# A change to a kernel

A Trainium2 kernel in raw Bass. Each change is traced through the code before it is run; then its result is given, and at the end why.

## The inputs

From the reference program:

~~~python
D_MODEL = 1024
BATCH = 1
SEQ = 512
DEPTH = 2
SSM_WIDTH = D_MODEL // 2
SSM_GROUP = 16
SSM_GROUPS = SSM_WIDTH // SSM_GROUP
SSM_STATE = 64
POOL_WIDTH = D_MODEL // 2
POOL_WINDOWS = (2, 4, 8, 16)
POOL_GROUP = POOL_WIDTH // len(POOL_WINDOWS)
HEAD_DIM = 64
N_HEADS = (D_MODEL // 2) // HEAD_DIM
N_KV_HEADS = 2
GQA_GROUP = N_HEADS // N_KV_HEADS
ATTN_WIDTH = N_HEADS * HEAD_DIM
KV_WIDTH = N_KV_HEADS * HEAD_DIM
BRANCH_WIDTH = D_MODEL // 2
N_BRANCH = 3
CMP_BLOCK = 32
CMP_STRIDE = 16
CMP_HIDDEN = 256
SEL_BLOCK = 64
SEL_TOP = 16
WINDOW = 512
Q_BLOCK = 64
ROPE_THETA = 10000.0
FF_HIDDEN = -(-8 * D_MODEL // (3 * 256)) * 256
DEEPNORM_ALPHA = (2 * DEPTH) ** 0.25
DEEPNORM_BETA = (8 * DEPTH) ** -0.25
LN_EPS = 1e-5
NEG = -1e30
IN_SIZES = (SSM_WIDTH, POOL_WIDTH, ATTN_WIDTH) + (KV_WIDTH,) * 6 + (3 * N_HEADS, N_BRANCH * D_MODEL)
IN_WIDTH = sum(IN_SIZES)
IN_OFFSETS = tuple(sum(IN_SIZES[:i + 1]) for i in range(len(IN_SIZES) - 1))
~~~

The reference program's inputs, by name, type and shape:

~~~text
x: float32 [1, 512, 1024]
positions: int32 [1, 512]
w_in: float32 [2, 1024, 5400]
ssm_a_re: float32 [2, 32, 64]
ssm_a_im: float32 [2, 32, 64]
ssm_log_dt: float32 [2, 32]
ssm_b_re: float32 [2, 32, 64, 16]
ssm_b_im: float32 [2, 32, 64, 16]
ssm_c_re: float32 [2, 32, 16, 64]
ssm_c_im: float32 [2, 32, 16, 64]
ssm_d: float32 [2, 512]
ssm_w_glu: float32 [2, 512, 1024]
pool_w: float32 [2, 4, 128, 128]
pool_scale: float32 [2, 512]
cmp_pos: float32 [2, 2, 32, 64]
cmp_w1: float32 [2, 2, 2048, 256]
cmp_b1: float32 [2, 2, 256]
cmp_w2: float32 [2, 2, 256, 64]
w_branch: float32 [2, 3, 512, 1024]
w_out: float32 [2, 1024, 1024]
ln_g: float32 [2, 2, 1024]
ln_b: float32 [2, 2, 1024]
ffn_w_in: float32 [2, 1024, 5632]
ffn_w_out: float32 [2, 2816, 1024]
~~~

## The kernel

This version passes the check below. Parts that the changes do not touch are left out, as marked.

~~~python
import math
from contextlib import ExitStack
import numpy as np
import concourse.bass as bass
from concourse import mybir
D, S, L, P = 1024, 512, 2, 128
KD = D // P
FF = 2816
KF = FF // P
HD, CH, NCMP, CSTR = 64, 256, 31, 16
NP = 32
SG, SC, SN = 32, 16, 64
TAP, NCH = 8, S // 8
GP = SG // 2
ALPHA = (2 * L) ** 0.25
EPS = 1e-5
NEG = -1e30
SCALE = HD ** -0.5
GELU_A, GELU_B = 0.044715, math.sqrt(2.0 / math.pi)
MAGIC = 12582912.0
TWO_PI_1 = 6.28125
# ... lines 22 to 28 stand in the diff
OB2 = OB1 + 4 * NB1
OGL = OB2 + 4 * NB2
OAT = OB1 + 12
OC = OGL + NGL
OO = OC + 2 * NC
# ... lines 34 to 42 stand in the diff
               ("cim", GP * SC), ("psc", 4), ("b1", 4), ("wpool", 4 * P), ("wg", KD * 32),
               ("w2", 4 * HD), ("pos", 2 * SC), ("dsk", SG)):
    SM[_n] = (_at, _at + _w)
    _at += _w
NSM = _at
# ... lines 48 to 52 left out
NCN = _at
def build_program(nc, wstream, w1s, smalls, norms, normrows, consts, xin, xtok, pos, out):
# ... lines 55 to 58 left out
    ds = bass.ds
    ADD, SUB, MUL, MAX, MIN = ALU.add, ALU.subtract, ALU.mult, ALU.max, ALU.min
    scr_u = nc.dram_tensor("scratch_u", (4, SC, 8, TAP, NCH), f32).ap()
    scr_x = nc.dram_tensor("scratch_x", (P, 4, D), f32).ap()
    scr_k = nc.dram_tensor("scratch_k", (4, SC, 8, 2 * P), f32).ap()
    base = -(-nc.sbuf_base // 32) * 32
    used = {}
    def place(name, at, shape, dt=f32):
        n = 1
        for d in shape[1:]:
            n *= d
        used[name] = (at, at + n)
        return nc.alloc_sbuf_tensor_at(name, shape, dt, offset=base + 4 * at)
# ... lines 72 to 81 left out
    top[0] += KD * S
    xh = own("xh", [P, KD, S], f32r)
    xl = own("xl", [P, KD, S], f32r)
    raw = own("raw", [P, 2, 1024])
    whi = own("whi", [P, 2, 1024], f32r)
# ... lines 87 to 94 stand in the diff
    xt = place("xt", xf_at, [P, 4, D])
    w1 = place("w1", big_at, [P, 2, 16 * CH])
    nsh = place("nsh", big_at + 8192, [P, 4, S], f32r)
    nsl = place("nsl", big_at + 10240, [P, 4, S], f32r)
    plh = place("plh", xf_at, [P, 4, S], f32r)
# ... lines 100 to 103 left out
    ys_at = top[0]
# ... lines 105 to 115 left out
    cn = own("cn", [P, NCN])
# ... lines 117 to 119 left out
    tiny = own("tiny", [P, 64])
# ... lines 121 to 123 left out
    sm = own("sm", [P, NSM])
    pa = place("pa", big_at + 8192, [P, 10, S])
    at = big_at + 8192 + 10 * S
# ... lines 127 to 138 left out
    at = big_at + 17408
# ... lines 140 to 147 left out
    at = big_at + 4096
# ... lines 149 to 153 left out
    at = xf_at
# ... lines 155 to 159 left out
    at = big_at + 8192
# ... lines 161 to 172 left out
    skip = place("skip", ys_at + 1024, [SC, SG, SC])
    at = ys_at
# ... lines 175 to 184 left out
    at = big_at + 12288
# ... lines 186 to 215 left out
    tg2 = place("tg2", big_at + 20480, [P, 2, S])
    xg = place("xg", big_at + 16384, [P, 4, D])
    gain_rows = place("gain_rows", kv_at, [P, D])
    shift_rows = place("shift_rows", used["toep"][0], [P, D])
    lnst = place("lnst", kv_at + 1024, [P, 4, 2, 6])
# ... lines 221 to 229 stand in the diff
        def sem(name):
            return ctx.enter_context(nc.semaphore(name))
        raw_loaded = [sem("raw_loaded_even"), sem("raw_loaded_odd")]
        hi_ready, lo_ready, slab_done = sem("hi_ready"), sem("lo_ready"), sem("slab_done")
        act_out_freed, dve_out_freed = sem("act_out_freed"), sem("dve_out_freed")
        x_in = [sem("x_in_%d" % g) for g in range(4)]
        x_hi, x_ready = sem("x_hi"), sem("x_ready")
        consts_in, small_head_in, small_in = sem("consts_in"), sem("small_head_in"), sem("small_in")
        w1_in = [sem("w1_keys_in"), sem("w1_values_in")]
        rope_arg, rope_done = sem("rope_arg"), sem("rope_done")
        toep_zero = sem("toep_zero")
        qgate_psum, qgate_copied, qgate_tok, qgate_tanh = (sem(n) for n in ("qgate_psum", "qgate_copied", "qgate_tok", "qgate_tanh"))
        k_shifted, krot_done = [sem("k_rope_shifted"), sem("k_cmp_shifted")], sem("krot_done")
        vtok_psum, vtok_ready = sem("vtok_psum"), sem("vtok_ready")
# ... lines 244 to 255 left out
        mats_ready = [mats_even_ready, sem("mats_odd_ready")]
        vmat_ready = sem("vmat_ready")
        toep_in = [sem("toep_in_even"), sem("toep_in_odd")]
        x_state_psum, x_state_taken, h_ready, y_psum, y8_ready, yt_psum, yfm_in = (sem(n) for n in ("x_state_psum", "x_state_taken", "h_ready", "y_psum", "y8_ready", "yt_psum", "yfm_in"))
        ygelu_ready, ys_hi, ys_ready = sem("ygelu_ready"), sem("ys_hi"), sem("ys_ready")
        qrot_psum, q_shifted, q_ready = sem("qrot_psum"), sem("q_shifted"), sem("q_ready")
        keys_split, keys_moved = sem("keys_split"), sem("keys_moved")
        cs_psum, cs_taken, cs_shift, cs_exp, cs_ready, cs_tpsum, cs_tready = (
            sem(n) for n in ("cs_psum", "cs_taken", "cs_shift", "cs_exp", "cs_ready", "cs_tpsum", "cs_tready"))
        s_psum, s_max, s_exp, s_ratio, p_first, p_second, s_tpsum, pt_first, pt_second, o_psum, o_hi, o_ready = (
            sem(n) for n in ("s_psum", "s_max", "s_exp", "s_ratio", "p_first", "p_second", "s_tpsum", "pt_first", "pt_second", "o_psum", "o_hi", "o_ready"))
        pool_ready, mix_psum, mix_hi_ready, mix_ready = sem("pool_ready"), sem("mix_psum"), sem("mix_hi_ready"), sem("mix_ready")
        glu_tanh, glu_raw, glu_hi, glu_ready = sem("glu_tanh"), sem("glu_raw"), sem("glu_hi"), sem("glu_ready")
# ... lines 269 to 275 stand in the diff
        block = ctx.enter_context(nc.Block())
        def tile_bank(fh, t):
# ... lines 278 to 285 stand in the diff
            return buf[:, 2 * g:2 * g + 2, 2 * P * half:2 * P * half + 2 * P].rearrange("p m (t j) -> p m t j", j=P)
        def b1_bank(i):
            return (0, 4, 0, 2, 4, 0, 2, 4, 0, 2, 0)[i]
        def unit_part(j, u):
            if j == 3 or u < 2:
# ... lines 291 to 321 left out
            shape = list(v.shape)
            shape[axis] = n
            return v.to_broadcast(shape)
        @block.sync
        def _(sp):
# ... lines 327 to 341 stand in the diff
                        for t in (2 * c - 4, 2 * c - 3):
                            sp.dma_start(scr_x[:, t, :], xt[:, t, :]).then_inc(x_stored, 16)
                    if c == 3:
                        sp.wait_ge(slab_done, l * NSLAB + 4)
# ... lines 346 to 354 stand in the diff
                else:
                    sp.wait_ge(x_ready, 2 * L * 8 + g // 2 + 1)
                cols = slice(2 * P * g, 2 * P * g + 2 * P)
                sp.dma_start(out[:, 0:2, cols], xt[:, 0:2, cols]).then_inc(out_done, 16)
            for t in (2, 3):
                sp.wait_ge(ln_x, (2 * L - 1) * 8 + t + 1)
                sp.dma_start(out[:, t, 0:S], xt[:, t, 0:S]).then_inc(out_done, 16)
                sp.wait_ge(x_ready, 2 * L * 8 + t + 1)
                sp.dma_start(out[:, t, S:], xt[:, t, S:]).then_inc(out_done, 16)
            sp.wait_ge(out_done, 128)
        @block.gpsimd
        def _(pool):
# ... lines 367 to 386 left out
            def tt(o, a, b, op):
                return pool.tensor_tensor(o, a, b, op)
# ... lines 389 to 398 left out
            for l in range(L):
# ... lines 400 to 408 left out
                for w in (1, 2, 4):
                    lo, n = slice(1, w + 1), slice(w + 1, 2 * w + 1)
# ... lines 411 to 455 left out
        def _(pe):
# ... lines 457 to 464 left out
            def x_slab(h, c, bank, freed, o):
                pe.wait_ge(lo_ready, h * 2 + (c + 3))
                pe.wait_ge(freed, o)
                products(bank, c % 2, [(k, k) for k in range(KD)], xh, xl).then_inc(slab_done, 1)
            def x_quarter(n, half, g, x_before):
                cols = slice(2 * P * half, 2 * P * half + 2 * P)
                dst = ps[:, 4 + n % 2, cols]
                pe.wait_ge(x_ready, x_before + 4 * half + g + 1)
                for k in (2 * g, 2 * g + 1):
                    opens = k == 0 and half == 0
# ... lines 475 to 492 left out
            def token_products(seed, high, low, fh, t, k0, hi, lo, last, parts=(0, 1)):
                dst = ps[:, tile_bank(fh, t), :]
# ... lines 495 to 511 left out
            def turn_tile(t):
                n = 2 * L - 1
                pe.wait_ge(ln_first, n * 2 + t)
                pe.wait_ge(ln_second, n * 4 + t + 1)
                for fh in range(2):
                    for m in range(4):
                        x = pe.transpose(ps[:, tile_bank(fh, t), P * m:P * m + P], xt[:, t, S * fh + P * m:S * fh + P * m + P], ident)
# ... lines 519 to 525 stand in the diff
                        c = at + fh * pairs + s
                        pe.wait_ge(lo_ready, c + 3)
                        if fh == 0:
                            pe.wait_ge(taken, each(s))
                        for t in range(4):
                            m = token_products(n != 2, whi[:, c % 2, :], wlo[:, c % 2, :], fh, t, 2 * s, hi, lo, fh == 0 and s == pairs - 1)
                        m.then_inc(slab_done, 1)
                b = at + 2 * pairs - 1
                ends = ((whi[:, (b - 2) % 2, :], wlo[:, (b - 2) % 2, :]), (whi[:, (b - 1) % 2, :], wlo[:, (b - 1) % 2, :]), (whi_end[:, 0, :], wlo_end[:, 0, :]))
                k = 2 * pairs - 6
                for s in range(3):
                    pe.wait_ge(lo_ready, b - 2 + s + 3)
                    for t in (0, 1):
                        m = token_products(n != 2, ends[s][0], ends[s][1], 1, t, k + 2 * s, hi, lo, s == 2)
                        if s == 2:
                            m.then_inc(t_psum, 1)
                for s in range(3):
                    m = token_products(n != 2, ends[s][0], ends[s][1], 1, 2, k + 2 * s, hi, lo, s == 2)
                m.then_inc(t_psum, 1)
                token_products(n != 2, ends[0][0], ends[0][1], 1, 3, k, hi, lo, False, (0,))
                turn_back(n, 0, rt)
                token_products(n != 2, ends[0][0], ends[0][1], 1, 3, k, hi, lo, False, (1,)).then_inc(slab_done, 1)
                token_products(n != 2, ends[1][0], ends[1][1], 1, 3, k + 2, hi, lo, False).then_inc(slab_done, 1)
                if n == 2 * L - 1:
                    turn_tile(2)
                token_products(n != 2, ends[2][0], ends[2][1], 1, 3, k + 4, hi, lo, True).then_inc(slab_done, 1)
# ... lines 552 to 578 left out
            for l in range(L):
                hl_ = l * (NSLAB // 2)
                ao = l * ACT_OUTS
                do = l * DVE_OUTS
# ... lines 583 to 626 left out
                def s5_kernels(b, j):
# ... lines 628 to 630 left out
                    for q in range(2):
                        for g in range(4):
                            for par in range(2):
                                rows = slice(64 * par, 64 * par + 64)
# ... lines 635 to 651 left out
                def s5_outputs(b, j):
# ... lines 653 to 668 left out
                    for gp in range(4):
                        for q in range(2):
                            for par in range(2):
                                rows = slice(64 * par, 64 * par + 64)
# ... lines 673 to 692 left out
                for i in range(2):
                    for j in range(2):
                        rows = slice(64 * j, 64 * j + 2 * NP)
# ... lines 696 to 751 left out
                def turned(i):
# ... lines 753 to 759 left out
                    for k in range(t + 1):
                        for kv in range(2):
                            bank, at = turned_at(i, kv)
# ... lines 763 to 850 left out
                for c in range(2 * NC):
                    q, pr = c % 5, c // 5
                    first = do + DC + 8 * pr
                    bank = (0, 2, 0, 1, 2)[q]
# ... lines 855 to 857 left out
                    pe.wait_ge(lo_ready, l * NSLAB + OC + c + 3)
                    if q == 0:
                        pe.wait_ge(mg_tanh, l * 4 + pr + 1)
                    else:
                        pe.wait_ge(dve_out_freed, first + {1: 4, 4: 8}[q])
                    if c == 1:
                        pe.wait_ge(glu_ready, l * 4 + 4)
                    hi, lo = {0: (plh, pll), 1: (glh, gll), 4: (nsh, nsl)}[q]
                    products(bank, c % 2, four, hi, lo)
                    products(bank + 1, c % 2, four_up, hi, lo).then_inc(slab_done, 1)
                to_tokens(l * 2, l * NSLAB + OO, KD // 2, mgh, mgl, do + 4 + DF, mg_ready, lambda s: l * 4 + s + 1, xt)
# ... lines 869 to 892 stand in the diff
                b = at + 2 * pairs - 1
                split_end_hi(b, 0, b - 3)
                if not last:
                    split_end_hi(b + 1, 1, b - 3)
            def slab_out(h, c):
                act.wait_ge(slab_done, h * 2 + (c + 3))
# ... lines 899 to 907 left out
            def seeds(fh, tiles=range(4)):
                for t in tiles:
                    act.activation(ps[:, tile_bank(fh, t), :], xt[:, t, S * fh:S * fh + S], ACT.Copy).then_inc(seeded, 1)
# ... lines 911 to 936 left out
            def ln_part(n, next_slab, rt):
                last = n == 2 * L - 1
# ... lines 939 to 961 left out
            for q in range(4):
                part = slice(2 * (q // 2), 2 * (q // 2) + 2), slice(4 * P * (q % 2), 4 * P * (q % 2) + 4 * P)
# ... lines 964 to 970 left out
            for l in range(L):
                hl_ = l * (NSLAB // 2)
# ... lines 973 to 1053 left out
                def load_toep(b, j):
                    act.wait_ge(k_stored, b * 16 + 16)
                    rows = scr_k[j].rearrange("c g x -> (c g) x")
# ... lines 1057 to 1102 left out
                def b1_out(i):
                    n, bank = OB1 + i, 6 if i == 11 else b1_bank(i)
# ... lines 1105 to 1162 left out
                def scale(i):
# ... lines 1164 to 1250 left out
                for c in range(1, NO - 1):
                    split_hi(0, l * NSLAB + OO + c)
                    if c == 1:
                        merged_hi(3)
                    if c == 2 and l == 0:
                        act.wait_ge(dve_out_freed, l * DVE_OUTS + 4 + DF)
# ... lines 1257 to 1284 stand in the diff
        @block.vector
        def _(dve):
            def split_lo(h, c):
                dve.wait_ge(hi_ready, h * 2 + (c + 1))
                dve.tensor_tensor(wlo[:, c % 2, :], raw[:, c % 2, :], whi[:, c % 2, :].bitcast(f32), SUB).then_inc(lo_ready, 1)
            def split_end_lo(c, slot):
                dve.wait_ge(hi_ready, c + 1)
                dve.tensor_tensor(wlo_end[:, slot, :], raw[:, c % 2, :], whi_end[:, slot, :].bitcast(f32), SUB).then_inc(lo_ready, 1)
            def slab_out(h, c):
                dve.wait_ge(slab_done, h * 2 + (c + 3))
            def tt(o, a, b, op):
                return dve.tensor_tensor(o, a, b, op)
# ... lines 1297 to 1372 left out
            def halves(n, half, g, rt, last):
# ... lines 1374 to 1383 left out
                x, hi = token_view(rt if n % 2 else xg, half, g), block_view(xh, half, g)
# ... lines 1385 to 1387 left out
            def ln_part(n, next_slab, rt):
# ... lines 1389 to 1392 left out
                last = n == 2 * L - 1
# ... lines 1394 to 1452 left out
            for l in range(L):
# ... lines 1454 to 1688 left out
                def scale(i):
# ... lines 1690 to 1728 left out
                def pool_sums(k, g):
                    w, src, dst = 1 << k, (upool, pla, plb, pla)[k], (pla, plb, pla, plb)[k]
# ... lines 1731 to 1811 left out
                for c in range(2 * NC):
# ... lines 1813 to 1818 left out
                    if q in (0, 1):
                        dst = (acc, tmp)[q]
# ... lines 1821 to 1823 left out
                        dve.scalar_tensor_tensor(dst[:, :, :].rearrange(flat), gates[:, gate:gate + 2, :].rearrange(flat), 1.0,
                                                 ps[:, 2 * q:2 * q + 2, :].rearrange(flat), ADD, MUL).then_inc(dve_out_freed, 2)
                    if q == 4:
                        slab_out(h, c)
                        dve.wait_ge(mg_tanh, l * 4 + pr + 2)
                        dve.scalar_tensor_tensor(tmp[:, :, :].rearrange(flat), tg2[:, :, :].rearrange(flat), 1.0,
                                                 ps[:, 2:4, :].rearrange(flat), ADD, MUL).then_inc(dve_out_freed, 4)
                    if q in (1, 4):
                        dve.drain()
                        x = tt(acc[:, :, :], acc[:, :, :], tmp[:, :, :], ADD)
# ... lines 1834 to 1845 stand in the diff
                    if not last:
                        split_end_lo(b + 1, 1)
# ... lines 1848 to 1892 stand in the diff
        n = 0
        def put(*parts):
            nonlocal n
            at = 0
            for part in parts:
                stream[l, n, :, at:at + part.shape[1], :] = part
                at += part.shape[1]
            n += 1
        def cols(a):
            return np.arange(a, a + P)
# ... lines 1903 to 1927 left out
        for m in range(0, 8, 2):
            for b in (1, 0):
                put(chunks(br[b], cols(P * m)), chunks(br[b], cols(P * (m + 1))))
            for c in (0, 1):
                put(chunks(w_in[l], cols(gate0 + P * (16 + m + c))))
            put(chunks(br[2], cols(P * m)), chunks(br[2], cols(P * (m + 1))))
        def by_tokens(w):
            rows = w.reshape(-1, 2, P, 2, 4, P).transpose(3, 0, 2, 1, 4, 5)
            for half in rows:
# ... lines 1937 to 1947 stand in the diff
        a, b = SM[name]
        sm[:, :, a:b] = x.reshape(L, P, b - a)
    def by_state(x):
        return np.moveaxis(x.reshape(L, GP, 2 * SN, *x.shape[3:]), 1, 2)
# ... lines 1952 to 1970 left out
    norms = np.zeros((P, L, 32), f)
# ... lines 1972 to 1974 left out
    normrows = np.stack([v["ln_g"][:, 0], v["ln_b"][:, 0]], 1).astype(f)
    xtok = v["x"][0].reshape(4, P, D).transpose(1, 0, 2)
    cn = np.zeros((P, NCN), f)
# ... lines 1978 to 1995 left out
    icnt = np.zeros((4, 16), f)
    for g in range(4):
        icnt[g] = 1.0 / np.minimum(np.arange(16) + 1, 2 << g)
    const("icnt", np.broadcast_to(icnt.reshape(1, 64), (P, 64)))
    inv = np.power(f(10000.0), -np.arange(0, HD, 2, dtype=f) / f(HD)).astype(f)
# ... lines 2001 to 2007 stand in the diff
    from concourse.bass_utils import run_bass_kernel_spmd
    arrays = {k: np.ascontiguousarray(a) for k, a in packed({k: np.asarray(a) for k, a in inputs.items()}).items()}
    nc = bacc.Bacc("TRN2", target_bir_lowering=False, num_devices=1)
    args = {k: nc.dram_tensor(k, a.shape, mybir.dt.from_np(a.dtype), kind="ExternalInput").ap() for k, a in arrays.items()}
    out = nc.dram_tensor("out", (P, 4, D), mybir.dt.float32, kind="ExternalOutput").ap()
# ... lines 2013 to 2016 left out
~~~

## The check

Each version is built for the chip and then run in the instruction-level simulator with its race detector on. The run must end, and the outputs must be finite and agree with the reference within bounds. A version can fail by a data race, a semaphore race, a deadlock, NaN or inf, wrong values, a read of memory that it has not written, or a refusal by the build. The simulator fills memory that was never written with NaN and refuses most reads of bytes that still belong to an earlier tile. The race detector takes semaphore waits and drains, with what follows from them, as order. Queue order serves between TensorE's matmuls and transposes, except in the row-tile case below; on another engine it does not order a compute instruction's write after an earlier compute instruction's read, whatever the distance. It also counts as data races, when nothing orders them, two engines on one PSUM bank and 32-partition quadrant, reads included; two matmuls from different row tiles of one tiling mode into one bank and quadrant; and two Pool instructions in which different Q7 cores both read or both write the same 16 partitions, the cores being counted from each operand's start partition. A wait on an engine's compute instruction covers its earlier compute instructions. Most reads of SBUF or PSUM bytes last written under another tensor's name are refused, padding included.

## Change 1, to the kernel above

~~~diff
--- before.py
+++ after.py
@@ -22,7 +22,9 @@
 TWO_PI_2 = 0.00193500518798828125
 TWO_PI_3 = 2 * math.pi - TWO_PI_1 - TWO_PI_2
 PI_F = 3.1415925
-NA1, NA2, NB1, NB2, NGL, NC, NO, NF, NG = 6, 4, 2, 4, 4, 10, KD, 2 * KF, KF
+NQ = (KF - 2) // 2
+NV = 7 * NQ
+NA1, NA2, NB1, NB2, NGL, NC, NO, NF, NG = 6, 4, 2, 4, 4, 10, KD, 4 + NV, KF
 OA1 = 0
 OA2 = OA1 + NA1
 OB1 = OA2 + NA2
@@ -34,9 +36,12 @@
 OF = OO + NO
 OG = OF + NF
 NSLAB = OG + NG
+NST = NSLAB - NV + 4 * NQ
+QUADS = OF + 4
 ACT_OUTS = OGL
 DGL, DC, DF = 0, 8, 40
-DVE_OUTS = DF + NF
+DVE_OUTS = DF
+FF_OUTS = NQ + 2
 SM = {}
 _at = 0
 for _n, _w in (("are", GP), ("aim", GP), ("ldt", GP), ("bre", GP * SC), ("bim", GP * SC), ("cre", GP * SC),
@@ -87,8 +92,9 @@
     wlo = own("wlo", [P, 2, 1024], f32r)
     big_at = top[0]
     top[0] += 2 * KF * S
-    hh = place("hh", big_at, [P, KF, S], f32r)
-    hl = place("hl", big_at + KF * S, [P, KF, S], f32r)
+    hid_f = place("hid_f", big_at, [P, KF, S])
+    hl = place("hl", big_at, [P, KF, S], f32r)
+    hh = place("hh", big_at + KF * S, [P, KF, S], f32r)
     gates = place("gates", big_at, [P, 16, S])
     whi_end = place("whi_end", big_at, [P, 3, 1024], f32r)
     wlo_end = place("wlo_end", big_at + 3072, [P, 3, 1024], f32r)
@@ -221,9 +227,17 @@
     lnmv = place("lnmv", kv_at + 1024 + 48, [P, 4, 2])
     lnrs = place("lnrs", kv_at + 1024 + 56, [P, 4])
     lnnb = place("lnnb", kv_at + 1024 + 64, [P, 4])
-    ft = place("ft", ys_at, [P, 2, S])
-    fa = place("fa", ys_at + 1024, [P, 2, S])
-    fb = place("fb", ys_at + 2048, [P, 2, S])
+    t_at = [big_at + 11264, big_at + 13312, big_at + 20480, ys_at]
+    tok_f = [place("tok_f%d" % i, t_at[i] + 1024, [P, 4, 256]) for i in range(4)]
+    tok_h = [place("tok_h%d" % i, t_at[i], [P, 4, 256], f32r) for i in range(4)]
+    tok_l = [place("tok_l%d" % i, t_at[i] + 1024, [P, 4, 256], f32r) for i in range(4)]
+    a11 = place("a11", big_at + 15360, [P, 1024])
+    a21 = place("a21", ys_at + 2048, [P, 1024])
+    a_x = [place("a_x0", ys_at + 3072, [P, 1024]), place("a_x1", big_at + 19456, [P, 1024])]
+    wq_h = place("wq_h", big_at + 16384, [P, 1024], f32r)
+    wq_l = place("wq_l", big_at + 17408, [P, 1024], f32r)
+    ft = place("ft", big_at + 18432, [P, S])
+    p5 = place("p5", big_at + 18944, [P, S])
     ctx = ExitStack()
     with ctx:
         ps = ctx.enter_context(nc.psum_tensor("ps", [P, 8, S], f32))
@@ -269,7 +283,11 @@
         mg_tanh, mg_raw, mg_hi, mg_ready = sem("mg_tanh"), sem("mg_raw"), sem("mg_hi"), sem("mg_ready")
         t_psum, ln_var, ln_sd, ln_scalars, ln_first, ln_second, xt_psum, ln_x = (
             sem(n) for n in ("t_psum", "ln_var", "ln_sd", "ln_scalars", "ln_first", "ln_second", "xt_psum", "ln_x"))
-        ff_tanh, ff_raw, ff_hi, ff_ready = sem("ff_tanh"), sem("ff_raw"), sem("ff_hi"), sem("ff_ready")
+        ff_tanh, ff_out = sem("ff_tanh"), sem("ff_out")
+        a11_in, a12_in, a21_in, a22_in = (sem(n) for n in ("a11_in", "a12_in", "a21_in", "a22_in"))
+        w_sums, t_sum, t_hi, t_ready = (sem(n) for n in ("w_sums", "t_sum", "t_hi", "t_ready"))
+        quad_act, quad_added, gated_second = (sem(n) for n in ("quad_act", "quad_added", "gated_second"))
+        hs_hi, hs_ready = sem("hs_hi"), sem("hs_ready")
         x_stored, x_back = sem("x_stored"), sem("x_back")
         rows_in, dressed, seeded = sem("rows_in"), sem("dressed"), sem("seeded")
         out_done = sem("out_done")
@@ -278,8 +296,28 @@
             return 4 + t if fh == 0 else t
         def turned_bank(half, g):
             return (4, 5, 0, 1)[g] if half == 0 else (6, 7, 2, 3)[g]
-        def f_bank(first, c):
-            return (4, 5, 2, 3)[c] if first else c
+        def f_bank(c):
+            return (4, 5, 2, 3)[c]
+        def quad_banks(q):
+            return (6, 7, 4, 5) if q % 2 == 0 else (0, 1, 2, 3)
+        def a22(q):
+            return a_x[q % 2][:, :]
+        def a12(q):
+            return a_x[1 - q % 2][:, :]
+        def quad_weights(q, v):
+            return (a11[:, :], raw[:, 1, :], raw[:, 0, :], a12(q), a21[:, :], raw[:, 1, :], a22(q))[v]
+        def quad_hi(w):
+            return (wq_h[:, :], whi[:, 0, :], whi[:, 1, :])[w % 3]
+        def quad_lo(w):
+            return (wq_l[:, :], wlo[:, 0, :], wlo[:, 1, :])[w % 3]
+        def quad_slab(l, q, v):
+            return l * NSLAB + QUADS + 7 * q + v
+        def first_half(buf, q):
+            return buf[:, 2 * q + 2:2 * q + 4, 0:256]
+        def second_half(buf, q):
+            return buf[:, 2 * q + 2:2 * q + 4, 256:512]
+        def two(x):
+            return x.rearrange("p (f n) -> p f n", f=2)
         def token_view(buf, half, g):
             return buf[:, 2 * half:2 * half + 2, 2 * P * g:2 * P * g + 2 * P].rearrange("p t (m j) -> p m t j", j=P)
         def block_view(buf, half, g):
@@ -327,15 +365,33 @@
             sp.dma_start(raw[:, 0, :], wstream[0, :, :]).then_inc(raw_loaded[0], 16)
             sp.wait_ge(x_hi, 2)
             sp.dma_start(raw[:, 1, :], wstream[1, :, :]).then_inc(raw_loaded[1], 16)
-            def load_slab(n, s):
+            def load_slab(n, s, skipped):
                 sp.wait_ge(lo_ready, n + 3)
-                sp.dma_start(raw[:, s, :], wstream[ds(n + 2, 1), :, :].rearrange("a p n -> p (a n)")).then_inc(raw_loaded[s], 16)
+                sp.dma_start(raw[:, s, :], wstream[ds(n + (2 - skipped), 1), :, :].rearrange("a p n -> p (a n)")).then_inc(raw_loaded[s], 16)
+            def load_quad(l, q):
+                at, done = l * NST + QUADS + 4 * q, 4 * (l * NQ + q)
+                if q == 0:
+                    sp.wait_ge(slab_done, l * NSLAB + OF + 2)
+                else:
+                    sp.wait_ge(w_sums, done - 1)
+                sp.dma_start(a11[:, :], wstream[at, :, :]).then_inc(a11_in, 16)
+                if q:
+                    sp.wait_ge(w_sums, done)
+                sp.dma_start(a22(q), wstream[at + 3, :, :]).then_inc(a22_in, 16)
+                if q:
+                    sp.wait_ge(lo_ready, quad_slab(l, q - 1, 4) + 3)
+                sp.dma_start(a21[:, :], wstream[at + 2, :, :]).then_inc(a21_in, 16)
+                if q:
+                    sp.wait_ge(lo_ready, quad_slab(l, q - 1, 6) + 3)
+                else:
+                    sp.wait_ge(t_sum, l * 4 + 4)
+                sp.dma_start(a12(q), wstream[at + 1, :, :]).then_inc(a12_in, 16)
             def load_w1(l, m):
                 j, part = m // 4, slice(1024 * (m % 4), 1024 * (m % 4) + 1024)
                 sp.dma_start(w1[:, j, part], w1s[l * 2 + j, :, part]).then_inc(w1_in[j], 16)
             for l in range(L):
                 for c in range(8):
-                    load_slab(l * NSLAB + c, c % 2)
+                    load_slab(l * NSLAB + c, c % 2, l * (NSLAB - NST))
                     if c == 2 and l:
                         sp.wait_ge(ln_x, l * 16)
                     if c in (2, 3) and l:
@@ -346,9 +402,19 @@
                     if c in (3, 4, 5, 6):
                         load_w1(l, 2 * c - 6)
                         load_w1(l, 2 * c - 5)
-                with sp.Fori(0, NSLAB // 2 - 4 - (l == L - 1)) as h:
+                with sp.Fori(0, (OF + 2 - 8) // 2) as h:
                     for s in range(2):
-                        load_slab(l * NSLAB + 8 + h * 2 + s, s)
+                        load_slab(l * NSLAB + 8 + h * 2 + s, s, l * (NSLAB - NST))
+                for q in range(NQ):
+                    load_quad(l, q)
+                at = l * NST + QUADS + 4 * NQ
+                sp.wait_ge(w_sums, 4 * (l + 1) * NQ)
+                sp.dma_start(raw[:, 0, :], wstream[at, :, :]).then_inc(raw_loaded[0], 16)
+                sp.wait_ge(lo_ready, quad_slab(l, NQ - 1, 5) + 3)
+                sp.dma_start(raw[:, 1, :], wstream[at + 1, :, :]).then_inc(raw_loaded[1], 16)
+                with sp.Fori(0, NG // 2 - (l == L - 1)) as h:
+                    for s in range(2):
+                        load_slab(l * NSLAB + OG + h * 2 + s, s, (l + 1) * (NSLAB - NST))
             for g in range(4):
                 if g % 2 == 0:
                     sp.wait_ge(ln_x, (2 * L - 1) * 8 + g // 2 + 1)
@@ -519,7 +585,7 @@
                     x.then_inc(xt_psum, 1)
             def to_tokens(n, at, pairs, hi, lo, freed, taken, each, rt):
                 for fh in range(2):
-                    if fh:
+                    if fh and n % 2 == 0:
                         pe.wait_ge(dve_out_freed, freed)
                     residual(n, fh)
                     for s in range(pairs - 3 * fh):
@@ -869,24 +935,58 @@
                 first_pair(l * 2 + 1, l * NSLAB + OF, xt)
                 for c in (2, 3):
                     x_slab(hl_ + OF // 2, c, c, dve_out_freed, do + DF + (c + 1))
-                with pe.Fori(0, NF // 4 - 1) as i:
-                    for c in range(4):
-                        h = hl_ + OF // 2 + 2 + i * 2
-                        x_slab(h, c, c, dve_out_freed, do + DF + 4 + i * 4 + (c + 1))
-                to_tokens(l * 2 + 1, l * NSLAB + OG, KF // 2, hh, hl, do + 4 + DVE_OUTS, ff_ready, lambda s: l * KF + 2 * s + 2, xt)
+                def quad_product(q, v, bank, hi, lo, opens=False):
+                    w = 7 * q + v
+                    pe.wait_ge(lo_ready, quad_slab(l, q, v) + 3)
+                    for f in range(2):
+                        dst = ps[:, bank, 256 * f:256 * f + 256]
+                        for k in range(4):
+                            at = slice(P * (4 * f + k), P * (4 * f + k) + P)
+                            skip = not opens or f == 1
+                            pe.matmul(dst, quad_hi(w)[:, at], hi(k), start=opens and f == 0 and k == 0, stop=False, skip_group_check=skip)
+                            pe.matmul(dst, quad_hi(w)[:, at], lo(k), start=False, stop=False, skip_group_check=skip)
+                            m = pe.matmul(dst, quad_lo(w)[:, at], hi(k), start=False, stop=k == 3, skip_group_check=skip)
+                    m.then_inc(slab_done, 1)
+                def x_block(kb, half):
+                    cols = slice(256 * half, 256 * half + 256)
+                    return lambda k: xh[:, 4 * kb + k, cols], lambda k: xl[:, 4 * kb + k, cols]
+                def t_block(i):
+                    return lambda k: tok_h[i][:, k, :], lambda k: tok_l[i][:, k, :]
+                for q in range(NQ):
+                    a, e, c, b = quad_banks(q)
+                    done = l * NQ + q
+                    pe.wait_ge(ff_out, l * FF_OUTS + q + 1)
+                    quad_product(q, 0, a, *x_block(0, 0), opens=True)
+                    pe.wait_ge(t_ready, l * 4 + 1)
+                    quad_product(q, 1, e, *t_block(0), opens=True)
+                    pe.wait_ge(t_ready, l * 4 + 2)
+                    pe.wait_ge(quad_act, 5 * done + 1)
+                    quad_product(q, 2, c, *t_block(1))
+                    quad_product(q, 3, a, *x_block(1, 0))
+                    pe.wait_ge(t_ready, l * 4 + 3)
+                    pe.wait_ge(quad_act, 5 * done + 3)
+                    quad_product(q, 4, c, *t_block(2))
+                    quad_product(q, 5, b, *x_block(1, 1))
+                    pe.wait_ge(t_ready, l * 4 + 4)
+                    pe.wait_ge(quad_added, 2 * done + 1)
+                    quad_product(q, 6, c, *t_block(3))
+                to_tokens(l * 2 + 1, l * NSLAB + OG, KF // 2, hh, hl, None, hs_ready, lambda s: l * (KF // 2) + s + 1, xt)
             turn_tile(3)
         @block.scalar
         def _(act):
+            stages = [0]
+            def loads(pairs):
+                return (pairs - stages[0] * (NV // 2)) * 16
             def split_hi(h, c):
-                act.wait_ge(raw_loaded[c % 2], (h + (c // 2 + 1)) * 16)
+                act.wait_ge(raw_loaded[c % 2], loads(h + (c // 2 + 1)))
                 act.wait_ge(slab_done, h * 2 + (c + 1))
                 act.activation(whi[:, c % 2, :], raw[:, c % 2, :], ACT.Copy).then_inc(hi_ready, 1)
             def split_end_hi(c, slot, free):
-                act.wait_ge(raw_loaded[c % 2], (c // 2 + 1) * 16)
+                act.wait_ge(raw_loaded[c % 2], loads(c // 2 + 1))
                 act.wait_ge(slab_done, free + 3)
                 act.activation(whi_end[:, slot, :], raw[:, c % 2, :], ACT.Copy).then_inc(hi_ready, 1)
             def split_next_hi(c, free):
-                act.wait_ge(raw_loaded[c % 2], (c // 2 + 1) * 16)
+                act.wait_ge(raw_loaded[c % 2], loads(c // 2 + 1))
                 act.wait_ge(slab_done, free + 3)
                 act.activation(whi[:, c % 2, :], raw[:, c % 2, :], ACT.Copy).then_inc(hi_ready, 1)
             def stage_splits(at, pairs, last):
@@ -1257,28 +1357,88 @@
                         seeds(1)
                 stage_splits(l * NSLAB + OO, KD // 2, False)
                 ln_part(l * 2, l * NSLAB + OF, xt)
-                def ff_pairs(h, i, first, last=False):
-                    for c in range(4):
-                        if not first or c == 3:
-                            split_hi(h, c + 1)
-                        if last:
-                            seeds(0, (c,))
-                        if c % 2 == 0:
-                            slab_out(h, c)
-                            act.activation(ft[:, c // 2, :], ps[:, f_bank(first, c), :], ACT.Tanh, scale=0.5).then_inc(ff_tanh, 1)
-                        else:
-                            act.wait_ge(ff_raw, l * KF + i * 2 + (c // 2 + 1))
-                            act.activation(hh[:, ds(i * 2 + c // 2, 1), :].rearrange("p a n -> p (a n)"), fb[:, c // 2, :], ACT.Copy, scale=0.5 / ALPHA)\
-                               .then_inc(ff_hi, 1)
-                ff_pairs(hl_ + OF // 2, 0, True)
-                with act.Fori(0, NF // 4 - 2) as i:
-                    ff_pairs(hl_ + OF // 2 + 2 + i * 2, i + 1, False)
-                act.wait_ge(dressed, (l + 1) * KD)
-                ff_pairs(hl_ + OF // 2 + 2 + (NF // 4 - 2) * 2, NF // 4 - 1, False, True)
-                for c in range(1, NG - 1):
+                def pair_tanh(i, buf):
+                    act.wait_ge(slab_done, l * NSLAB + OF + 2 * i + 3)
+                    act.activation(buf[:, :], ps[:, f_bank(2 * i), :], ACT.Tanh, scale=0.5).then_inc(ff_tanh, 1)
+                def token_hi(i):
+                    act.wait_ge(t_sum, l * 4 + i + 1)
+                    act.activation(tok_h[i][:, :, :], tok_f[i][:, :, :], ACT.Copy).then_inc(t_hi, 1)
+                def quad_split_hi(q, v):
+                    if v > 6:
+                        q, v = q + 1, v - 7
+                    done, n = l * NQ + q, quad_slab(l, q, v)
+                    if q == NQ:
+                        act.wait_ge(raw_loaded[v], loads(n // 2 + 1))
+                        act.wait_ge(slab_done, n)
+                        act.activation(whi[:, v, :], raw[:, v, :], ACT.Copy).then_inc(hi_ready, 1)
+                        return
+                    if v in (0, 3, 6):
+                        act.wait_ge({0: a11_in, 3: a12_in, 6: a22_in}[v], 16 * (done + 1))
+                    else:
+                        act.wait_ge(w_sums, 4 * done + {1: 1, 2: 2, 4: 3, 5: 4}[v])
+                    act.wait_ge(slab_done, n)
+                    act.activation(quad_hi(7 * q + v), quad_weights(q, v), ACT.Copy).then_inc(hi_ready, 1)
+                def hidden_hi(s):
+                    act.wait_ge(ff_out, l * FF_OUTS + (s + 2 if s < 4 else FF_OUTS))
+                    if s < 4:
+                        act.wait_ge(slab_done, quad_slab(l, NQ - 1, 1 + s // 2) + 3)
+                    act.activation(hh[:, 2 * s:2 * s + 2, :], hid_f[:, 2 * s:2 * s + 2, :], ACT.Copy, scale=0.5 / ALPHA).then_inc(hs_hi, 1)
+                for i in range(2):
+                    token_hi(i)
+                act.wait_ge(t_sum, l * 4 + 4)
+                quad_split_hi(0, 0)
+                pair_tanh(0, ft)
+                quad_split_hi(0, 1)
+                for i in range(2, 4):
+                    token_hi(i)
+                for q in range(NQ):
+                    last = q == NQ - 1
+                    a, e, c, b = quad_banks(q)
+                    done, outs = l * NQ + q, l * FF_OUTS + q + 2
+                    quad_split_hi(q, 2)
+                    if q == 0:
+                        pair_tanh(1, p5)
+                    act.wait_ge(slab_done, quad_slab(l, q, 0) + 3)
+                    act.activation(ps[:, c, :], ps[:, a, :], ACT.Copy).then_inc(quad_act, 1)
+                    quad_split_hi(q, 3)
+                    if q:
+                        act.wait_ge(gated_second, done)
+                    else:
+                        act.wait_ge(ff_out, outs)
+                    act.wait_ge(slab_done, quad_slab(l, q, 1) + 3)
+                    act.activation(p5[:, :], ps[:, e, :], ACT.Copy).then_inc(quad_act, 1)
+                    quad_split_hi(q, 4)
+                    if last:
+                        act.wait_ge(ff_out, outs)
+                        act.wait_ge(dressed, l * KD + 4)
+                        seeds(0, (0,))
+                    act.wait_ge(slab_done, quad_slab(l, q, 2) + 3)
+                    act.activation(ps[:, b, :], ps[:, c, :], ACT.Copy).then_inc(quad_act, 1)
+                    quad_split_hi(q, 5)
+                    if last:
+                        seeds(0, (1, 2))
+                    quad_split_hi(q, 6)
+                    act.wait_ge(ff_out, outs)
+                    act.wait_ge(slab_done, quad_slab(l, q, 3) + 3)
+                    act.activation(ft[:, :], ps[:, a, :], ACT.Tanh, scale=0.5).then_inc(quad_act, 1)
+                    if last:
+                        stages[0] = l + 1
+                        hidden_hi(0)
+                    quad_split_hi(q, 7)
+                    if last:
+                        seeds(0, (3,))
+                        hidden_hi(1)
+                    quad_split_hi(q, 8)
+                    act.wait_ge(quad_added, 2 * done + 2)
+                    act.activation(two(p5[:, :]), first_half(hid_f, q), ACT.Tanh, scale=0.5).then_inc(quad_act, 1)
+                hidden_hi(2)
+                hidden_hi(3)
+                for c in range(2, NG - 1):
                     split_hi(0, l * NSLAB + OG + c)
-                    if c == 2:
-                        act.wait_ge(dve_out_freed, l * DVE_OUTS + 4 + DVE_OUTS)
+                    if c < KF // 2 - 2:
+                        hidden_hi(c + 2)
+                    if c == 6:
+                        act.wait_ge(dressed, (l + 1) * KD)
                         seeds(1)
                 stage_splits(l * NSLAB + OG, KF // 2, l == L - 1)
                 ln_part(l * 2 + 1, (l + 1) * NSLAB, xt)
@@ -1834,12 +1994,14 @@
                         dve.drain()
                     if q == 4:
                         x.then_inc(mg_raw, 1)
-                def stage(at, pairs, last_low=False, last=False):
+                def stage(at, pairs, last_low=False, last=False, c0=1, extra=None):
                     b = at + 2 * pairs - 1
-                    for c in range(1, 2 * pairs - 1):
+                    for c in range(c0, 2 * pairs - 1):
                         if c == pairs + 1:
                             first_stats(at + pairs + 2)
                         split_lo(0, at + c)
+                        if extra:
+                            extra(c)
                         if c == 1 and last_low:
                             low_parts(3)
                     split_end_lo(b, 0)
@@ -1848,45 +2010,148 @@
                 stage(l * NSLAB + OO, KD // 2, True)
                 ln_part(l * 2, l * NSLAB + OF, xt)
                 def dress(i, step):
-                    cols = ds(i * P, P)
+                    cols = slice(i * P, i * P + P)
                     if step == 0:
                         tt(xt[:, :, cols], xt[:, :, cols], bc(gain_rows[:, cols], 1, 4), MUL)
                     else:
                         dve.drain()
                         tt(xt[:, :, cols], xt[:, :, cols], bc(shift_rows[:, cols], 1, 4), ADD).then_inc(dressed, 1)
-                def ff_pairs(h, i, first, piece=None):
-                    for c in range(4):
-                        if not first or c == 3:
-                            split_lo(h, c + 1)
-                        if piece is not None and c % 2:
-                            dress(piece, c // 2)
-                        p = c // 2
-                        if c % 2 == 0:
-                            dve.wait_ge(ff_tanh, l * KF + i * 2 + (p + 1))
-                            dve.scalar_tensor_tensor(fa[:, p, :], ft[:, p, :], 1.0, ps[:, f_bank(first, c), :], ADD, MUL)
-                        else:
-                            dve.drain()
-                            slab_out(h, c)
-                            tt(fb[:, p, :], fa[:, p, :], ps[:, f_bank(first, c), :], MUL).then_inc(ff_raw, 1)
-                            dve.wait_ge(ff_hi, l * KF + i * 2 + (p + 1))
-                            o = ds(i * 2 + p, 1)
-                            dve.scalar_tensor_tensor(hl[:, o, :].rearrange("p a n -> p (a n)"), fb[:, p, :], 0.5 / ALPHA,
-                                                     hh[:, o, :].rearrange("p a n -> p (a n)").bitcast(f32), MUL, SUB).then_inc(ff_ready, 1)
-                            dve.drain()
-                            dve.memset(tiny[:, 0:1], 0.0).then_inc(dve_out_freed, 2)
-                ff_pairs(hl_ + OF // 2, 0, True)
-                dve.wait_ge(rows_in, (l + 1) * 32)
-                with dve.Fori(0, KD) as i:
-                    ff_pairs(hl_ + OF // 2 + 2 + i * 2, i + 1, False, i)
-                with dve.Fori(0, NF // 4 - 1 - KD) as i:
-                    ff_pairs(hl_ + OF // 2 + 2 + 2 * KD + i * 2, i + 1 + KD, False)
-                stage(l * NSLAB + OG, KF // 2, last=l == L - 1)
+                def x_quadrant(kb, half):
+                    return xg[:, 2 * half:2 * half + 2, S * kb:S * kb + S].rearrange("p t (m j) -> p m t j", j=P)
+                def t_view(i):
+                    return tok_f[i][:, :, :].rearrange("p m (t j) -> p m t j", j=P)
+                def token_lo(i):
+                    dve.wait_ge(t_hi, l * 4 + i + 1)
+                    tt(tok_l[i][:, :, :], tok_f[i][:, :, :], tok_h[i][:, :, :].bitcast(f32), SUB).then_inc(t_ready, 1)
+                def pair_out(i, buf):
+                    dve.wait_ge(ff_tanh, l * 2 + i + 1)
+                    dve.scalar_tensor_tensor(buf[:, :], buf[:, :], 1.0, ps[:, f_bank(2 * i), :], ADD, MUL)
+                    dve.drain()
+                    dve.wait_ge(slab_done, l * NSLAB + OF + 2 * i + 4)
+                    tt(hid_f[:, i, :], buf[:, :], ps[:, f_bank(2 * i + 1), :], MUL).then_inc(ff_out, 1)
+                def quad_split_lo(q, v):
+                    if v > 6:
+                        q, v = q + 1, v - 7
+                    dve.wait_ge(hi_ready, quad_slab(l, q, v) + 1)
+                    if q == NQ:
+                        tt(wlo[:, v, :], raw[:, v, :], whi[:, v, :].bitcast(f32), SUB).then_inc(lo_ready, 1)
+                        return
+                    w = 7 * q + v
+                    tt(quad_lo(w), quad_weights(q, v), quad_hi(w).bitcast(f32), SUB).then_inc(lo_ready, 1)
+                def sum_1(q):
+                    dve.drain()
+                    dve.wait_ge(a22_in, 16 * (l * NQ + q + 1))
+                    dve.wait_ge(a21_in, 16 * (l * NQ + q + 1))
+                    tt(raw[:, 1, :], a21[:, :], a22(q), ADD).then_inc(w_sums, 1)
+                def sum_2(q):
+                    dve.drain()
+                    dve.wait_ge(a11_in, 16 * (l * NQ + q + 1))
+                    tt(raw[:, 0, :], raw[:, 1, :], a11[:, :], SUB).then_inc(w_sums, 1)
+                def sum_3(q):
+                    dve.drain()
+                    tt(a21[:, :], a11[:, :], a21[:, :], SUB).then_inc(w_sums, 1)
+                def sum_4(q):
+                    dve.drain()
+                    dve.wait_ge(a12_in, 16 * (l * NQ + q + 1))
+                    tt(raw[:, 1, :], a12(q), raw[:, 0, :], SUB).then_inc(w_sums, 1)
+                def second_up(q):
+                    c = quad_banks(q)[2]
+                    dve.wait_ge(quad_act, 5 * (l * NQ + q) + 2)
+                    dve.wait_ge(slab_done, quad_slab(l, q, 4) + 3)
+                    tt(second_half(hid_f, q), two(p5[:, :]), two(ps[:, c, :]), ADD).then_inc(quad_added, 1)
+                def second_gate(q):
+                    b = quad_banks(q)[3]
+                    dve.wait_ge(slab_done, quad_slab(l, q, 5) + 3)
+                    tt(first_half(hid_f, q), two(p5[:, :]), two(ps[:, b, :]), ADD).then_inc(quad_added, 1)
+                def first_gated(q):
+                    a = quad_banks(q)[0]
+                    dve.wait_ge(quad_act, 5 * (l * NQ + q) + 4)
+                    dve.scalar_tensor_tensor(ft[:, :], ft[:, :], 1.0, ps[:, a, :], ADD, MUL)
+                def second_gated(q):
+                    dve.wait_ge(quad_act, 5 * (l * NQ + q) + 5)
+                    dve.scalar_tensor_tensor(first_half(hid_f, q), two(p5[:, :]), 1.0, first_half(hid_f, q), ADD, MUL).then_inc(gated_second, 1)
+                def second_out(q):
+                    dve.drain()
+                    tt(second_half(hid_f, q), first_half(hid_f, q), second_half(hid_f, q), MUL)
+                def first_out(q):
+                    c = quad_banks(q)[2]
+                    dve.drain()
+                    dve.wait_ge(slab_done, quad_slab(l, q, 6) + 3)
+                    tt(first_half(hid_f, q), two(ft[:, :]), two(ps[:, c, :]), MUL).then_inc(ff_out, 1)
+                def hidden_lo(s):
+                    dve.wait_ge(hs_hi, l * (KF // 2) + s + 1)
+                    part = slice(2 * s, 2 * s + 2)
+                    dve.scalar_tensor_tensor(hl[:, part, :], hid_f[:, part, :], 0.5 / ALPHA, hh[:, part, :].bitcast(f32), MUL, SUB)\
+                       .then_inc(hs_ready, 1)
+                tt(t_view(0), x_quadrant(0, 1), x_quadrant(0, 0), SUB).then_inc(t_sum, 1)
+                dve.drain()
+                tt(t_view(1), x_quadrant(1, 1), t_view(0), SUB).then_inc(t_sum, 1)
+                tt(t_view(2), x_quadrant(1, 1), x_quadrant(0, 1), SUB).then_inc(t_sum, 1)
+                dve.drain()
+                tt(t_view(3), x_quadrant(1, 0), t_view(1), SUB).then_inc(t_sum, 1)
+                sum_1(0)
+                token_lo(0)
+                quad_split_lo(0, 0)
+                pair_out(0, ft)
+                sum_2(0)
+                quad_split_lo(0, 1)
+                token_lo(1)
+                for q in range(NQ):
+                    last = q == NQ - 1
+                    if q:
+                        second_gated(q - 1)
+                    quad_split_lo(q, 2)
+                    if q:
+                        second_out(q - 1)
+                    else:
+                        pair_out(1, p5)
+                        token_lo(2)
+                    sum_3(q)
+                    quad_split_lo(q, 3)
+                    if q:
+                        first_out(q - 1)
+                    sum_4(q)
+                    quad_split_lo(q, 4)
+                    if q == 0:
+                        token_lo(3)
+                    if q == 3:
+                        dve.wait_ge(rows_in, (l + 1) * 32)
+                    if 3 <= q < 7:
+                        dress(q - 3, 0)
+                        dress(q - 3, 1)
+                    quad_split_lo(q, 5)
+                    quad_split_lo(q, 6)
+                    first_gated(q)
+                    second_up(q)
+                    if not last:
+                        sum_1(q + 1)
+                    quad_split_lo(q, 7)
+                    if last:
+                        hidden_lo(0)
+                    else:
+                        sum_2(q + 1)
+                    second_gate(q)
+                    quad_split_lo(q, 8)
+                    if last:
+                        hidden_lo(1)
+                second_gated(NQ - 1)
+                second_out(NQ - 1)
+                first_out(NQ - 1)
+                hidden_lo(2)
+                hidden_lo(3)
+                def out_extra(c):
+                    if c < KF // 2 - 2:
+                        hidden_lo(c + 2)
+                    if c < 6:
+                        dress(c + 2, 0)
+                        dress(c + 2, 1)
+                stage(l * NSLAB + OG, KF // 2, last=l == L - 1, c0=2, extra=out_extra)
                 ln_part(l * 2 + 1, (l + 1) * NSLAB, xt)
 def packed(v):
     f = np.float32
     w_in, w_br = v["w_in"], v["w_branch"]
     heads = np.concatenate([np.r_[h * HD:(h + 1) * HD] for j in range(4) for h in (j, j + 4)])
-    stream = np.zeros((L, NSLAB, P, 8, P), f)
+    stream = np.zeros((L, NST, P, 8, P), f)
     def chunks(w, cols):
         return w[:, cols].reshape(-1, P, len(cols)).transpose(1, 0, 2)
     for l in range(L):
@@ -1937,11 +2202,16 @@
                 for pair in half:
                     put(pair.reshape(P, 8, P))
         by_tokens(v["w_out"][l])
-        for i in range(KF):
-            put(chunks(v["ffn_w_in"][l], cols(P * i)))
-            put(chunks(v["ffn_w_in"][l], cols(FF + P * i)))
+        w_ff = v["ffn_w_in"][l]
+        for i in range(2):
+            put(chunks(w_ff, cols(P * i)))
+            put(chunks(w_ff, cols(FF + P * i)))
+        for i in range(2, KF, 2):
+            for at in (0, FF):
+                for rows in (slice(0, D // 2), slice(D // 2, D)):
+                    put(chunks(w_ff[rows], cols(at + P * i)), chunks(w_ff[rows], cols(at + P * i + P)))
         by_tokens(v["ffn_w_out"][l])
-        assert n == NSLAB
+        assert n == NST
     w1s = v["cmp_w1"].reshape(L * 2, 16, P, CH).transpose(0, 2, 1, 3).reshape(L * 2, P, 16 * CH)
     sm = np.zeros((L, P, NSM), f)
     def fill(name, x):
@@ -2001,7 +2271,7 @@
     const("inv", np.tile(inv, 4))
     const("sum4", np.concatenate([np.eye(32, 24, dtype=f)] * 4))
     xin = v["x"][0].T.reshape(KD, P, 4, P).transpose(1, 2, 0, 3).reshape(P, 4, D)
-    return {"wstream": stream.reshape(L * NSLAB, P, 1024), "w1s": w1s, "smalls": sm, "norms": norms, "normrows": normrows, "consts": cn,
+    return {"wstream": stream.reshape(L * NST, P, 1024), "w1s": w1s, "smalls": sm, "norms": norms, "normrows": normrows, "consts": cn,
             "xin": xin, "xtok": xtok, "pos": v["positions"].astype(np.int32)}
 def kernel(**inputs):
     import concourse.bacc as bacc
~~~

### Trace

1. The hunks in order.
 - Constants: NQ=10, NV=70, NF=74, so OF=66, QUADS=70, OG=140, NSLAB=162, NST=132. DVE_OUTS=40, FF_OUTS=12.
 - SBUF: `hid_f` and `hl` share big_at, and `hh` moves to big_at+11264. New are `tok_*`, `a11`, `a21`, `a_x`, `wq_*` and `p5`; `ft` moves and is halved.
 - Semaphores: the ff set is replaced. Helpers map quads to banks and weights.
 - SP: `load_slab` gains a skip, and `load_quad` is new.
 - PE: seven products per quad; one `dve_out_freed` wait goes for odd n.
 - ACT and DVE: the feed-forward bodies are rewritten.
 - `packed`: 40 quad slabs per layer.

2. Stream indices. At l=0, n ends at 67 and loads slab 69. Quads take 70..109, then 110 and 111. `load_slab(140,0,30)` loads 112, and n=161 loads 133, which is layer 1's slab 1. Layer 1 opens with 162+2-30=134, its quads start at 202, and its last load is 321+2-60=263 of 264. `loads` subtracts 35 pairs per finished stage: slab 140 asks 71-35=36 loads, and 35 came before. `stages[0]` changes before `quad_split_hi(q, 7)`. This closes.

3. Split slots. `quad_hi(w)` uses w%3: w=0 wq, w=1 whi0, w=2 whi1. Slabs 68 and 69 used whi0 and whi1. The wait `slab_done >= n` means slab n-3 is done, since slab c leaves c+3. At the end w=67, 68, 69 use whi0, whi1, wq, and slabs 140 and 141 return to whi0 and whi1 with waits 140 and 141. This closes.

4. Arithmetic. S1=a21+a22, S2=S1-a11, S3=a11-a21, S4=a12-S2. T1=B12-B11, T2=B22-T1, T3=B22-B12, and t3=B21-T2. Bank a holds a11·B11+a12·B21. Bank c becomes P1+S2·T2, then +S3·T3, then +a22·t3. Bank b becomes the copied U2 plus S4·B22. `second_up` writes c plus P5 into `hid_f` before v6, and `second_gate` writes b plus P5 into `hid_f`. These are Winograd's four outputs. The packing order gate-K0, gate-K1, up-K0, up-K1 matches at, at+1, at+2, at+3.

5. Does a matmul with start=False add to ACT's copy in c and b? The Trainium skill's PSUM page says ACT writes leave the has_written bits alone, so they must already be set. Quad 0 has c=4, b=5, written across the bank by the first feed-forward pair. Quad 1 has c=2, b=3, written by slabs 68 and 69. No quad opens c or b, so the bits stay set. For a and e only f=0, k=0 starts; f=1 finds clear bits and overwrites, and the second visit to a adds. This closes.

6. Bank conflicts in a quad.
 - v2 waits `quad_act` 5·done+1 (a copied to c). v4 waits +3 (c copied to b). v6 waits `quad_added` 2·done+1.
 - `first_gated` waits +4, after ACT's tanh of a, so `second_up` cannot meet ACT's read of c.
 - Quad q waits `ff_out` q+1. For q=2 that is 3, reached by `first_out(0)`, which follows every DVE read and, through quad_act, ACT's reads of banks 6, 7, 4, 5.
 - Quads 0 and 1 wait for 1 and 2, the two `pair_out`s, which free 4,5 and 2,3.

7. ft and p5. ACT's tanh into ft waits `ff_out` q+2, which is `first_out(q-1)`. The p5 copy waits `gated_second` l·10+q, and the tanh into p5 waits both `quad_added` steps. `second_out` and `first_out` each drain before touching the halves again. No stale value is possible.

8. Weight buffers, q to q+1.
 - a11 reloads after w_sums 4(q+1)-1, that is `sum_3`, its last reader.
 - a22(q+1) is a12(q)'s buffer and waits `sum_4`; a21 waits lo of v4; a12(q+1) is a22(q)'s buffer and waits lo of v6.
 - raw0 and raw1 are overwritten only after a drain, and ACT's reads are covered because lo waited on `hi_ready`.
 - raw1 reloads after lo(9,5), raw0 after w_sums 40(l+1).

9. xg (big_at+16384..20480) is read by the T sums and lies under wq, ft, p5 and a_x1. ACT waits `t_sum` l·4+4 before `quad_split_hi(0,0)`; SP waits it before a12(0). DVE's wq_l write waits on that `hi_ready`. `token_lo(1)` overwrites T2 in place, and T2 is read by the fourth sum; the drains in `sum_1` and `sum_2` stand between. What writes xg is in left-out lines; the printed halves already read it back.

10. Deadlock, first quad. ACT issues hi(0,0), tanh 0, hi(0,1), whose w_sums 1 comes from `sum_1(0)` before DVE waits for anything of quad 0. hi(0,2) needs w_sums 2, after `pair_out(0)`, whose tanh is already issued. `token_lo(2)` needs t_hi 3, issued before the loop. hi(0,5) needs `sum_4`, ahead of lo(0,4). hi(0,8) needs w_sums 5: `sum_1(1)` follows `second_up(0)`, needing slab (0,4) only. A middle quad repeats this with `first_out(q-1)` ahead of ACT's tanh. In quad 9 ACT's `ff_out` wait of 11 is `first_out(8)`, before lo(9,4). No cycle appears.

11. hh over live data. `hidden_hi(0)` and (1) overwrite tok0, used by v1, and wait slab (9,1); 2 and 3 overwrite tok1 and wait (9,2). From s=4 (a11, wq, ft, p5, a_x1, tok2) the wait is `ff_out` 12, after slab (9,6). `hl` replaces `hid_f` element for element, and later readers name `hl`. `whi_end` and `wlo_end` over hl tiles 0..11 wait for slabs through b-3, after which fh=1 needs tiles 16 up.

12. Seeds. Bank 4..7 seeds follow `ff_out` 11, so quad 8's readers are done, and `dressed` l·8+4 comes from quads 3..6. `seeds(1)` at c=6 follows `hidden_hi(4)`'s wait on 12, covering quad 9's banks 0..3, and dresses 4..7 come at c=2..5. That stands in for the removed PE wait, given that `residual` (left out) waits on seeds. Hidden steps number 4+7=11=KF/2.

13. `a_x0` reaches ys_at+4096, beyond the old ys_at+3072; the neighbours are left out. The SP wait at slab_done OF+2 covers slab 65, so merge-stage PE reads are finished.

14. No count, bank or buffer traced fails. The riskiest new access is accumulation onto ACT's copies in banks c and b, closed by never opening those banks and by the `quad_act` waits. The forecast is a pass, with residual doubt over the ys_at extent.

Verdict before the run: it passes the check (chance of passing: 82 in 100).

### Result

The version passed the check. It also gave the right result on a Trainium2 chip.

## Why change 1 passed

A near version deadlocked:

~~~text
DeadlockException: Deadlock detected!
simulate(): machine quiescent with 43 timeline(s) still parked — deadlock:
  core 0 I-14189: parked on SemWait { wait: SyncWait { sync_type: semaphore, id: 104, ant_name: Some("slab_done"), wait_mode: sem_ge_reg, wait_value: None, wait_reg: Some("Activation_tmp_14186") }, receive_overhead_ns: 8 }
  core 0 I-17432: parked on SemWait { wait: SyncWait { sync_type: semaphore, id: 203, ant_name: Some("glu_tanh"), wait_mode: sem_ge_reg, wait_value: None, wait_reg: Some("DVE_tmp_17429") }, receive_overhead_ns: 7 }
[cut]
~~~

From that version to this one:

~~~diff
--- before.py
+++ after.py
@@ -41,5 +41,5 @@
 ACT_OUTS = OGL
 DGL, DC, DF = 0, 8, 40
-DVE_OUTS = DF + 4
+DVE_OUTS = DF
 FF_OUTS = NQ + 2
 SM = {}
~~~

The fragile place is a base that outlives the layer. `do = l * DVE_OUTS` is added to the layer's `dve_out_freed` thresholds, so `DVE_OUTS` must equal what DVE increments per layer.

Change 1 removes the feed-forward's `dve.memset(tiny[:, 0:1], 0.0).then_inc(dve_out_freed, 2)`: 2 for each of 22 pairs, 44 per layer. `pair_out` and `first_out` signal `ff_out` instead. What remains prints as 2, 2 and 4 per group of five merge slabs, four groups, 32; `DC` = 8 puts 8 before them in left-out lines. That makes 40 per layer, and `DVE_OUTS = DF` is 40. Printed waits such as `do + 4 + DF` reach 44 in layer 0, so left-out lines must also give 4 once (inferred); they do not recur per layer.

The near version has `DVE_OUTS = DF + 4`, 44. Layer 0 is untouched, its base being 0. Layer 1's thresholds based on `do` each ask for 4 more than in the passing version, and later increments cannot make up the 4 where they depend on the product that is waiting. Likely PE parks on one of them in layer 1; then ACT waits on `slab_done` and DVE on `glu_tanh`, as the message shows. The PE line is not among the printed part, so pair and layer are likely only.

The rule comes from the code: a cumulative wait's base advances by exactly the increments made. The near version was not run on the chip as far as the text shows; a threshold never reached would hang there too.

The trace in hindsight. The forecast was right, but the constant that the near version breaks was never tested. Step 1 gives the new counts yet never sums the remaining `dve_out_freed` increments against `DVE_OUTS`; step 12 treats only the one PE wait removed.

Step 10 has two false absolutes. "before DVE waits for anything of quad 0": `sum_1(0)` itself waits `a22_in` and `a21_in` for quad 0. "needing slab (0,4) only": `second_up(0)` also waits `quad_act` 5·done+2, and `sum_1(1)` waits its two loads. The order still holds. Step 7's `first_out(q-1)` and `gated_second` waits hold for quads 1 to 9 only: in quad 0 both are the `ff_out` wait that `pair_out(1)` meets.

Steps 9, 12 and 13 lean on left-out lines: the writer of `xg`, `residual`, the `ys_at` neighbours. The pass settles them for the simulator, and the correct chip result leaves no sign of harm there.

To carry over. When a change removes increments of a semaphore whose waits use a per-layer base, recount the increments left per layer and compare the total with the stride constant.
